# Transformer layer with forget-gate attention, paged key-value cache, and MLP

A Trainium2 kernel in raw Bass, and a series of changes to it. Each change is traced through the code, then its result is given.

The kernel runs one layer over a 512-token prompt plus eight short sample sequences whose past keys and values sit in cache pages. Weights arrive through `w_raw`, are split into `w_hi` on the scalar engine and `w_lo` on the vector engine, and are multiplied on the tensor engine into PSUM accumulators. Prompt attention walks `NU` = 64 units, one per head and 128-row query tile: scores land in a PSUM bank, the vector engine adds the gate bias and finds the row maximum, the scalar engine takes the exponential with its row sum, and GpSimd normalises one of four `probs` slots. Cached sequences are woven into the same unit loop at `PAGE_SLOT` and `SEQ_SLOT` positions. Each engine has its own instruction stream, and counting semaphores order every exchange between them.

## The inputs

The reference program's inputs, by name, type and shape:

~~~text
x_prompt: float32 [1, 512, 2048]
x_sample: float32 [8, 4, 2048]
cache_k: float32 [1, 80, 128, 4, 128]
cache_v: float32 [1, 80, 128, 4, 128]
cache_logf: float32 [1, 80, 128, 16]
page_table: int32 [8, 8]
attn_norm: float32 [1, 2048]
w_qkv: float32 [1, 2048, 3072]
q_norm: float32 [1, 128]
k_norm: float32 [1, 128]
w_fgate: float32 [1, 2048, 16]
b_fgate: float32 [1, 16]
w_o: float32 [1, 2048, 2048]
mlp_norm: float32 [1, 2048]
w_up: float32 [1, 2048, 8192]
w_down: float32 [1, 8192, 2048]
~~~

## The kernel

This version passes the check below. Parts that the changes do not touch are left out, as marked.

~~~python
from contextlib import ExitStack
import concourse.bass as bass
from concourse import mybir
F32 = mybir.dt.float32
F32R = mybir.dt.float32r
I32 = mybir.dt.int32
ACT = mybir.ActivationFunctionType
ALU = mybir.AluOpType
AX = mybir.AxisListType
P = 128
BIG = 1.0e30
def fox_layer(nc, x_prompt, x_sample, cache_k, cache_v, cache_logf, page_table, attn_norm, w_qkv, q_norm,
              k_norm, w_fgate, b_fgate, w_o, mlp_norm, w_up, w_down,
              y_prompt, y_sample, nk_prompt, nv_prompt, nf_prompt, nk_sample, nv_sample, nf_sample):
    _, SEQ, D = x_prompt.shape
    NB, DS, _ = x_sample.shape
    _, NPOOL, PAGE, NKV, HD = cache_k.shape
    NH = cache_logf.shape[3]
    NPG = page_table.shape[1]
    DFF = w_up.shape[2]
    GRP = NH // NKV
    NS = NB * DS
    T = SEQ + NS
    HALF = T // 2
    QT = SEQ // P
    TT = QT + 1
    KC = D // P
    UC = 8
    FB = UC
    NBLK = DFF // P // FB
    KVC = NKV * HD
    SCALE = float(HD) ** -0.5
    EPS = 1e-6
    PAST = NPG * PAGE
    R = 32
    RQ = GRP * DS
    NU = NH * QT
    NPS = 4
    TURN_LAG, VALUE_LAG = 3, 4
    PAGE_SLOT = [1 + n * 13 // 16 for n in range(NB * NPG)]
    SEQ_SLOT = [PAGE_SLOT[NPG * b + NPG - 1] + 1 for b in range(NB)]
    assert PAGE == P and HD == P and SEQ == 4 * P and HALF * 4 <= 2048 and NPG == 8 and KC == 2 * UC
    assert NH == 16 and GRP == 4 and NB == 8 and NKV * R == P and NPG * NH == P
    with ExitStack() as ctx:
        def sem(name):
            return ctx.enter_context(nc.semaphore(name))
        base = -(-nc.sbuf_base // 64) * 64
        top = [base]
        def at(name, shape, dt, offset=None):
            n = 4
            for s in shape[1:]:
                n *= s
            if offset is None:
                offset = top[0]
                top[0] += -(-n // 64) * 64
            return nc.alloc_sbuf_tensor_at(name, shape, dt, offset=offset), offset, offset + n
# ... lines 57 to 77 left out
        eps_t, _, _ = at("eps_t", [P, 1], F32)
        g_attn, _, _ = at("g_attn", [P, KC], F32)
        g_mlp, _, _ = at("g_mlp", [P, KC], F32)
        g_kq, _, _ = at("g_kq", [P, NKV + NH], F32)
        g_qk1, _, _ = at("g_qk1", [P, 2], F32)
        bf, _, _ = at("bf", [NH, 1], F32)
        pages, _, _ = at("pages", [1, NB * NPG], I32)
        tokc, _, _ = at("tokc", [P, TT, NH], F32)
        nmax, _, _ = at("nmax", [P, NPS], F32)
        rsum, _, _ = at("rsum", [P, NPS], F32)
        rinv, _, _ = at("rinv", [P, NPS], F32)
        pg_off, _, _ = at("pg_off", [P, NB], F32)
        new_sum, _, _ = at("new_sum", [P, NB, DS], F32)
        new_key, _, _ = at("new_key", [P, NB, DS], F32)
        new_q, _, _ = at("new_q", [P, NB], F32)
        s_ckn, _, _ = at("s_ckn", [P, 2, DS], F32)
        s_cq, _, _ = at("s_cq", [P, 2, 1], F32)
        s_nmax, _, _ = at("s_nmax", [P, 2, 1], F32)
        s_nbias, _, _ = at("s_nbias", [P, 2, 1], F32)
# ... lines 97 to 128 left out
        v_tok, _, o = at("v_tok", [P, QT, KVC], F32, w_raw_at)
        assert o <= w_raw_at + 4 * 2 * UC * P
        probs, _, o = at("probs", [P, NPS, SEQ], F32, w_hi_at)
        assert o <= w_lo_at
        c_row, _, o = at("c_row", [P, 2, SEQ], F32, w_lo_at)
        pT, _, o = at("pT", [P, 2, SEQ], F32, o)
        assert o <= w_lo_end
        c_dec, _, o = at("c_dec", [P, 2, PAST], F32, tmp_a_at)
        assert o <= tmp_c_at
        spT, _, _ = at("spT", [P, NPG, P], F32, tmp_c_at)
        lf_page, _, _ = at("lf_page", [P, NB * NPG, NH], F32, kq_at + 4 * T * (NKV + NH - 4))
        c_pg, _, _ = at("c_pg", [P, NB, PAGE], F32, kq_at + 4 * T * (NKV + NH - 2))
        ps = ctx.enter_context(nc.psum_tensor("ps", [P, 8, 512], F32))
        psf = ps[:, :, :].rearrange("p b n -> p (b n)")
        c_rows = nc.dram_tensor("c_rows", [NH, SEQ], F32).ap()
        c_cache = nc.dram_tensor("c_cache", [NB, NH, NPG, PAGE], F32).ap()
        SCORE_BANK, PT_BANK, OUT_BANK, SEQ_BANK = 2, 4, 5, 6
        def unit_of(u):
            return u // QT, u % QT, (u % QT + 1) * P
        NEW_SLOT = [s + (s % QT == QT - 1) for s in SEQ_SLOT]
        MIX_SLOT = SEQ_SLOT[NB - 1] + 6
        def kv_move(n):
            src = ps[:, SEQ_BANK + n % 2, :]
            if n == 4:
                return v_new[:], src[0:NS]
            if n == 9:
                return k_tok[0:NS, QT, :], src[0:NS]
            dst = v_tok[:, :, n * P:(n + 1) * P] if n < 4 else k_tok[:, 0:QT, (n - 5) * P:(n - 4) * P]
            return dst, src.rearrange("p (t d) -> p t d", d=P)
        def pages_of(slot):
            return [n for n in range(NB * NPG) if PAGE_SLOT[n] == slot]
        def seq_at(slot, lag):
            return [b for b in range(NB) if SEQ_SLOT[b] + lag == slot]
        def halves(ap):
            return ap.rearrange("p (a n) -> p a n", a=2)
        def acc(slot, rows=P):
            return ps[0:rows, 2 * slot:2 * slot + 2, 0:HALF]
# ... lines 166 to 182 left out
        w_hi_made = sem("w_hi_made")
        w_lo_made = sem("w_lo_made")
        unit_used = sem("unit_used")
        acc_free = [sem("acc_free0"), sem("acc_free1")]
        f_chain = sem("f_chain")
        f_exp = sem("f_exp")
        f_turned = sem("f_turned")
        tokc_made = sem("tokc_made")
        c_stored = sem("c_stored")
        head_ssq = sem("head_ssq")
        head_sq = sem("head_sq")
        head_lo = sem("head_lo")
        head_std = sem("head_std")
        head_rec = sem("head_rec")
        head_done = sem("head_done")
        lf_loaded = sem("lf_loaded")
        kv_turned = sem("kv_turned")
        kv_act = sem("kv_act")
        kv_dve = sem("kv_dve")
        kv_stored = sem("kv_stored")
        lf_stored = sem("lf_stored")
        csum_done = sem("csum_done")
        csum_evac = sem("csum_evac")
        new_chain = sem("new_chain")
        new_spread = sem("new_spread")
        c_loaded = [sem("c_loaded0"), sem("c_loaded1")]
        cdiag_made = sem("cdiag_made")
        score_done = sem("score_done")
        biased = sem("biased")
        max_made = sem("max_made")
        exp_made = sem("exp_made")
        rinv_made = sem("rinv_made")
        normed = sem("normed")
        p_turned = sem("p_turned")
        pT_act = sem("pT_act")
        pT_dve = sem("pT_dve")
        pv_done = sem("pv_done")
        out_evac = sem("out_evac")
        page_loaded = [sem(f"page_loaded{i}") for i in range(8)]
# ... lines 222 to 253 left out
        U_V, U_K, U_Q, U_O, U_M = 2, 10, 18, 50, 82
        T_V, T_K, T_Q, T_O, T_M = 1, 5, 9, 25, 41
        BLK_U, BLK_T = 32, 24
# ... lines 257 to 264 left out
        def k_slot(p):
            return k_low[:, p, :] if p < 4 else k_high[:, p - 4, :]
        def page_numbers(engine, b):
            return [engine.value_load(pages[0:1, b * NPG + p:b * NPG + p + 1], min_val=0, max_val=NPOOL - 1)
                    for p in range(NPG)]
        block = ctx.enter_context(nc.Block())
        @block.sync
        def _(sp):
            def load_unit(i, k, src):
                if not isinstance(i, int) or 4 * i + k >= 4:
                    sp.wait_ge(w_lo_made, 4 * i + (k - 3))
                sp.dma_start(w_raw[:, k % 4, :, 0:src.shape[2]], src).then_inc(w_loaded[k % 4], 16)
            def cols(view, half, col):
                return view[:, half * UC:(half + 1) * UC, col:col + P] if isinstance(col, int) else \
                    view[:, half * UC:(half + 1) * UC, bass.ds(col, P)]
# ... lines 280 to 301 left out
            for n in range(2, NKV):
                for half in range(2):
                    u = U_V + 2 * n + half
                    load_unit(u // 4, u % 4, cols(w_qkv_v, half, D + KVC + n * P))
            for n in range(NKV):
                for half in range(2):
                    u = U_K + 2 * n + half
                    load_unit(u // 4, u % 4, cols(w_qkv_v, half, D + n * P))
                if n == 0:
                    sp.wait_ge(f_chain, 5)
                    sp.dma_start(c_rows, cT[:, 0:SEQ]).then_inc(c_stored, 16)
            with sp.Fori(0, NH // 2) as i:
                for k in range(4):
                    load_unit(i + (U_Q + k) // 4, (U_Q + k) % 4, cols(w_qkv_v, k % 2, i * (2 * P) + (k // 2) * P))
            for u in range(U_O, U_O + 2):
                k = u - U_O
                load_unit(u // 4, u % 4, cols(w_o_v, k % 2, (k // 2) * P))
            def load_c_row(n):
                if n >= 2:
                    sp.wait_ge(biased, QT * (n - 1))
                sp.dma_start(c_row[:, n % 2, :], c_rows[n:n + 1, :].rearrange("o s -> (o s)").partition_broadcast(P)
                             ).then_inc(c_loaded[n % 2], 16)
            def load_k_page(b, p, reg):
                if b:
                    sp.wait_ge(k_turned, (b - 1) * NPG + p + 1)
                sp.dma_start(k_slot(p), kp[bass.ds(reg, 1)].rearrange("o p f -> p (o f)")
                             ).then_inc(page_loaded[p], 16)
            def load_v_page(b, p, reg):
                if b >= 2 and p == 0:
                    sp.wait_ge(s_pv, b - 1)
                sp.dma_start(v_page[:, b % 2, p, :], vp[bass.ds(reg, 1)].rearrange("o p f -> p (o f)")
                             ).then_inc(v_loaded[b % 2], 16)
            def load_c_dec(b):
                if b >= 2:
                    sp.wait_ge(s_logit, 2 * (b - 1))
                for g in range(NKV):
                    rows = c_cache[b, g * GRP:(g + 1) * GRP].rearrange("h n p -> h (n p)")
                    sp.dma_start(c_dec[g * R:g * R + RQ, b % 2, :],
                                 rows.unsqueeze(1).to_broadcast([GRP, DS, PAST])).then_inc(cdec_loaded[b % 2], 16)
            sp.wait_ge(pages_loaded, 16)
            ahead = page_numbers(sp, 0)
            sp.wait_ge(c_stored, 16)
            sp.wait_ge(kv_turned, 1)
            load_c_row(0)
# ... lines 346 to 353 left out
            for u in range(NU):
# ... lines 355 to 381 left out
                for b in seq_at(u, 1):
                    if b + 2 < NB:
                        load_c_dec(b + 2)
            sp.wait_ge(pv_done, NU)
            for u in range(U_O + 2, U_O + 6):
                k = u - U_O
# ... lines 388 to 419 left out
        def _(pool):
            nc.gpsimd.memset(ident[:], 0.0).then_inc(const_made, 1)
            nc.gpsimd.memset(ones[:], 1.0).then_inc(const_made, 1)
            nc.gpsimd.memset(causal[:], 0.0).then_inc(const_made, 1)
            nc.gpsimd.memset(eps_t[:], EPS).then_inc(const_made, 1)
            pool.wait_ge(const_made, 4)
            nc.gpsimd.affine_select(out=ident[:], in_=ident[:], compare_op=ALU.not_equal, fill=1.0, base=0,
                                    pattern=[[-1, P]], channel_multiplier=1).then_inc(const_made, 1)
            nc.gpsimd.affine_select(out=tri[:], in_=ones[:], compare_op=ALU.is_ge, fill=0.0, base=0,
                                    pattern=[[1, P]], channel_multiplier=-1).then_inc(const_made, 1)
            nc.gpsimd.affine_select(out=causal[:], in_=causal[:], compare_op=ALU.is_ge, fill=BIG, base=0,
                                    pattern=[[-1, P]], channel_multiplier=1).then_inc(const_made, 1)
            nc.gpsimd.memset(earlier[:], 0.0).then_inc(const_made, 1)
            nc.gpsimd.affine_select(out=own[:], in_=ones[:, 0:NB * NB].rearrange("p (a b) -> p a b", a=NB),
                                    compare_op=ALU.is_equal, fill=0.0, base=0,
                                    pattern=[[1, NB], [-1, NB]], channel_multiplier=0).then_inc(const_made, 1)
            nc.gpsimd.affine_select(out=expand[:].rearrange("p (g h i) -> p g h i", g=NKV, i=DS),
                                    in_=ones[0:NH, :].rearrange("p (g h i) -> p g h i", g=NKV, i=DS),
                                    compare_op=ALU.is_equal, fill=0.0, base=0,
                                    pattern=[[-GRP, NKV], [-1, R // DS], [0, DS]], channel_multiplier=1
# ... lines 440 to 453 left out
            pool.wait_ge(const_loaded, 16 * 4)
            nc.gpsimd.tensor_copy(g_kq[:, 0:NKV], g_qk1[:, 0:1].to_broadcast([P, NKV])).then_inc(gains_made, 1)
            nc.gpsimd.tensor_copy(g_kq[:, NKV:NKV + NH], g_qk1[:, 1:2].to_broadcast([P, NH])).then_inc(gains_made, 1)
            def load_cached_gates(a, b):
                with pool.Fori(a, b) as i:
# ... lines 459 to 464 left out
            def add_squares(n):
                for c in range(1, KC):
                    pool.wait_ge(sq_made, KC * n + c + 1)
                    if n or c > 1:
                        pool.wait_ge(sq_added, (KC - 1) * n + c - 1)
                    nc.gpsimd.tensor_tensor(tmp_c[:, 0, :], tmp_c[:, 0, :], tmp_b[:, c % 2, :], ALU.add
                                            ).then_inc(sq_added, 1)
# ... lines 472 to 479 left out
            def diagonal(n):
                pool.wait_ge(c_loaded[n % 2], 16 * (n // 2 + 1))
                if n >= 2:
                    pool.wait_ge(biased, QT * (n - 1))
                nc.gpsimd.tensor_tensor(c_diag[:, n % 2], c_row[:, n % 2].rearrange("p (t s) -> p t s", s=P),
                                        causal[:].unsqueeze(1).to_broadcast([P, QT, P]), ALU.add
                                        ).then_inc(cdiag_made, 1)
            def normalise(u):
                n, t, w = unit_of(u)
                pool.wait_ge(rinv_made, u + 1)
                nc.gpsimd.tensor_scalar(probs[:, u % NPS, 0:w], probs[:, u % NPS, 0:w], rinv[:, u % NPS:u % NPS + 1],
                                        None, ALU.mult).then_inc(normed, 1)
            def pack(b):
                c0 = SEQ + DS * b
                if b >= 2:
                    pool.wait_ge(new_scored, b - 1)
                nc.gpsimd.tensor_copy(q_pack[:, b % 2, :, 0:RQ].rearrange("p g (h i) -> p g h i", i=DS),
                                      kq[:, NKV:NKV + NH, c0:c0 + DS].rearrange("p (g h) i -> p g h i", g=NKV))
                nc.gpsimd.tensor_copy(k_pack[:, b % 2], kq[:, 0:NKV, c0:c0 + DS]).then_inc(q_packed, 1)
            diagonal(0)
            diagonal(1)
            for u in range(1, NU + 1):
# ... lines 502 to 504 left out
                if u == 2:
                    pool.wait_ge(head_done, NKV + NH)
                    nc.gpsimd.memset(c_dec[:], 0.0).then_inc(cdec_zeroed, 1)
                if u == 3:
                    pack(0)
# ... lines 510 to 515 left out
        def _(act):
            def split(i, k):
                act.wait_ge(w_loaded[k % 4], 16 * i + (k // 4) * 16 + 16)
                if not isinstance(i, int) or 4 * i + k >= 2:
                    act.wait_ge(unit_used, 4 * i + (k - 1))
                nc.scalar.copy(w_hi[:, k % 2], w_raw[:, k % 4]).then_inc(w_hi_made, 1)
            def gained_hi(gain, c):
                nc.scalar.activation(act_hi[:, c, :], xT[:, c, :], ACT.Identity, scale=gain[:, c:c + 1]
                                     ).then_inc(act_hi_made, 1)
# ... lines 525 to 537 left out
            def root_of_mean(n):
                act.wait_ge(ssq_ready, n + 1)
                nc.scalar.activation(halves(tmp_a[:, 0, :]), acc(2), ACT.Sqrt, bias=eps_t[:], scale=1.0 / D
                                     ).then_inc(std_ready, 1)
# ... lines 542 to 544 left out
            split(1, 0)
            act.wait_ge(f_chain, 3)
            nc.scalar.activation(fe[:], fz[:, 1, :], ACT.Exp).then_inc(f_exp, 1)
            act.wait_ge(f_exp, 1)
            nc.scalar.activation(fe[:], fe[:], ACT.Ln, bias=1.0).then_inc(f_exp, 1)
            split(1, 1)
            for u in range(U_V + 4, U_K + 2):
                split(u // 4, u % 4)
            def head_root(m):
                if not (isinstance(m, int) and m == 0):
                    act.wait_ge(head_done, m)
                act.wait_ge(head_ssq, m + 1)
                nc.scalar.activation(halves(tmp_c[:, 0, :]), acc(2), ACT.Sqrt, bias=eps_t[:], scale=1.0 / HD
                                     ).then_inc(head_std, 1)
            def kq_tile(i, k, u0, t0, m0, ahead=True):
                u, t, m = u0 + 2 * k, t0 + k, m0 + k
                first = isinstance(i, int) and m + 2 * i == 0
# ... lines 562 to 570 left out
                nc.scalar.copy(sq_hi[:], tmp_b[:, 0, :]).then_inc(head_sq, 1)
            act.wait_ge(c_stored, 16)
            nc.scalar.copy(ones_r[:], ones[:])
            for i in range(NKV // 2):
# ... lines 575 to 577 left out
                for k in range(2):
                    kq_tile(i, k, U_Q, T_Q, NKV)
            kq_tile(NH // 2 - 1, 0, U_Q, T_Q, NKV)
            kq_tile(NH // 2 - 1, 1, U_Q, T_Q, NKV, ahead=False)
            def take_kv(n):
                act.wait_ge(kv_turned, n + 1)
                nc.scalar.copy(*kv_move(n)).then_inc(kv_act, 1)
            def exps(u):
                n, t, w = unit_of(u)
                act.wait_ge(max_made, u + 1)
                nc.scalar.activation(probs[:, u % NPS, 0:w], probs[:, u % NPS, 0:w], ACT.Exp,
                                     bias=nmax[:, u % NPS:u % NPS + 1], accum_out=rsum[:, u % NPS:u % NPS + 1]
                                     ).then_inc(exp_made, 1)
            def take_pT(u):
                n, t, w = unit_of(u)
                act.wait_ge(p_turned, u + 1)
                if u >= 2:
                    act.wait_ge(pv_done, u - 1)
                nc.scalar.copy(pT[:, u % 2, 0:w], ps[:, PT_BANK, 0:w]).then_inc(pT_act, 1)
            def take_out(h):
                act.wait_ge(pv_done, 2 * h + 2)
                nc.scalar.copy(kq[:, NKV + h // 2, (h % 2) * 2 * P:(h % 2 + 1) * 2 * P], ps[:, OUT_BANK, 0:2 * P]
                               ).then_inc(out_evac, 1)
# ... lines 601 to 607 left out
            def s_exps(b):
                act.wait_ge(s_bias, b + 1)
                nc.scalar.activation(sprob[:, 0:PAST + DS], sprob[:, 0:PAST + DS], ACT.Exp,
                                     bias=s_nbias[:, b % 2], accum_out=s_rsum[:, b % 2]).then_inc(s_exp, 1)
            def take_spT(b):
                act.wait_ge(s_turned, b + 1)
                nc.scalar.copy(spT[:].rearrange("p n r -> p (n r)"), psf[:, SEQ_BANK * 512:(SEQ_BANK + 2) * 512]
                               ).then_inc(spT_made, 1)
            def mixed_hi(c):
                act.wait_ge(s_out, NB)
                act.wait_ge(out_evac, 2 * c + 2)
                nc.scalar.copy(act_hi[:, c, :], kq[:, NKV + c, :]).then_inc(mix_hi, 1)
# ... lines 620 to 623 left out
            for u in range(NU + VALUE_LAG):
# ... lines 625 to 642 left out
                if u == NU:
                    act.wait_ge(p_turned, NU - 2)
                    split(U_O // 4, U_O % 4)
            act.wait_ge(p_turned, NU)
            split((U_O + 1) // 4, (U_O + 1) % 4)
            mixed_hi(NH - 1)
            def o_tile(i, k, start):
                u, t = U_O + 2 * k, T_O + k
                split(i + (u + 2) // 4, (u + 2) % 4)
                split(i + (u + 3) // 4, (u + 3) % 4)
                o_square(i, k, start)
# ... lines 654 to 686 left out
            def up_tiles(j):
                with act.Fori(0, FB // 2) as i:
                    for k in range(2):
                        up_tile(j, i, k)
            def down_units(j, i, ks):
                for k in ks:
                    u = U_M + 2 * FB + k
                    split(j * (BLK_U // 4) + i + (u + 2) // 4, (u + 2) % 4)
# ... lines 695 to 701 left out
            def take_y(c):
                act.wait_ge(y_turned, c + 1)
                o = 2048 + 1024 * (c % 2)
                nc.scalar.copy(y_tok[:, 0:QT, c * P:(c + 1) * P], psf[:, o:o + SEQ].rearrange("p (t d) -> p t d", d=P)
                               ).then_inc(y_evac, 1)
                nc.scalar.copy(y_tok[0:NS, QT, c * P:(c + 1) * P], psf[0:NS, o + SEQ:o + SEQ + P]).then_inc(y_evac, 1)
            for k in range(2):
                down_units(NBLK - 1, KC // 4 - 1, [k])
# ... lines 710 to 714 left out
        def _(dve):
            def split(i, k):
                dve.wait_ge(w_hi_made, 4 * i + k + 1)
                nc.vector.tensor_tensor(w_lo[:, k % 2], w_raw[:, k % 4], w_hi[:, k % 2], ALU.subtract
                                        ).then_inc(w_lo_made, 1)
# ... lines 720 to 722 left out
            def gained_lo(n, gain, c):
                dve.wait_ge(act_hi_made, KC * n + c + 1)
                nc.vector.scalar_tensor_tensor(out=act_lo[:, c, :], in0=xT[:, c, :], scalar=gain[:, c:c + 1],
                                               in1=act_hi[:, c, :], op0=ALU.mult, op1=ALU.subtract
                                               ).then_inc(act_lo_made, 1)
            def rms_inverse(n):
                dve.wait_ge(std_ready, n + 1)
                nc.vector.reciprocal(rstd, tmp_a[:, 0, :]).then_inc(rstd_ready, 1)
                dve.wait_ge(rstd_ready, n + 1)
            def take_scaled(dst, t, u_done, rows=P):
                dve.wait_ge(unit_used, u_done)
                return nc.vector.tensor_tensor(halves(dst), acc(t % 2, rows), halves(rstd[0:rows]), ALU.mult)
# ... lines 735 to 758 left out
            dve.wait_ge(const_loaded, 16 * 4)
            nc.vector.tensor_scalar(fz[:, 0, :], fz[:, 0, :], bf[:, 0:1], None, ALU.add).then_inc(f_chain, 1)
            dve.wait_ge(f_chain, 1)
            nc.vector.tensor_scalar(fz[:, 1, :], fz[:, 0, :], 0.0, -2.0, ALU.max, ALU.mult).then_inc(f_chain, 1)
            dve.wait_ge(f_chain, 2)
            nc.vector.tensor_tensor(fz[:, 1, :], fz[:, 1, :], fz[:, 0, :], ALU.add).then_inc(f_chain, 1)
            split(1, 0)
            dve.wait_ge(f_exp, 2)
            nc.vector.scalar_tensor_tensor(out=lfT[:], in0=fz[:, 0, :], scalar=0.0, in1=fe[:],
                                           op0=ALU.min, op1=ALU.subtract).then_inc(f_chain, 1)
            dve.wait_ge(f_chain, 4)
            new_lf = lfT[:, SEQ:T].rearrange("p (b i) -> p b i", i=DS)
            new_c = cT[:, SEQ:T].rearrange("p (b i) -> p b i", i=DS)
            nc.vector.tensor_copy(new_c[:, :, 0], new_lf[:, :, 0]).then_inc(new_chain, 1)
            for n in range(1, DS):
                dve.wait_ge(new_chain, n)
                nc.vector.tensor_tensor(new_c[:, :, n], new_c[:, :, n - 1], new_lf[:, :, n], ALU.add
                                        ).then_inc(new_chain, 1)
            nc.vector.tensor_tensor_scan(cT[:, 0:SEQ], ones[0:NH, 0:1].to_broadcast([NH, SEQ]), lfT[:, 0:SEQ], 0.0,
                                         ALU.mult, ALU.add).then_inc(f_chain, 1)
            split(1, 1)
            def v_take(n):
                take_scaled(vT[:, n, :], T_V + n, U_V + 2 * n + 2).then_inc(acc_free[(T_V + n) % 2], 1)
            def v_tile(n):
                for u in range(U_V + 2 * n + 2, U_V + 2 * n + 4):
                    split(u // 4, u % 4)
                v_take(n)
            v_take(0)
            v_tile(1)
            dve.wait_ge(f_turned, 1)
# ... lines 789 to 793 left out
            nc.vector.tensor_tensor(new_key[:], new_sum[:], tok_mask[:].unsqueeze(1).to_broadcast([P, NB, DS]),
                                    ALU.add).then_inc(new_spread, 1)
            dve.wait_ge(new_spread, 2)
            nc.vector.tensor_tensor(new_sum[:], new_sum[:], tok_sel[:].unsqueeze(1).to_broadcast([P, NB, DS]),
                                    ALU.mult).then_inc(new_spread, 1)
            dve.wait_ge(new_spread, 3)
            nc.vector.tensor_reduce(new_q[:], new_sum[:], AX.X, ALU.add).then_inc(new_spread, 1)
            for n in range(2, NKV):
                v_tile(n)
            def norm_head(m, s):
# ... lines 804 to 810 left out
                nc.vector.scalar_tensor_tensor(out=dst, in0=tmp_a[:, s, :], scalar=gain, in1=tmp_c[:, 0, :],
                                               op0=ALU.mult, op1=ALU.mult).then_inc(head_done, 1)
            def kq_tile(i, k, u0, t0, m0, ahead=True):
                u, t, m = u0 + 2 * k, t0 + k, m0 + k
                if ahead:
# ... lines 816 to 823 left out
                dve.wait_ge(head_sq, 4 * i + (2 * m + 2))
                nc.vector.tensor_tensor(sq_lo[:], tmp_b[:, 0, :], sq_hi[:], ALU.subtract).then_inc(head_lo, 1)
            dve.wait_ge(gains_made, 3)
            dve.wait_ge(c_stored, 16)
            for i in range(NKV // 2):
                for k in range(2):
# ... lines 830 to 840 left out
                                    ).then_inc(csum_evac, 1)
            with dve.Fori(2, NH // 2 - 1) as i:
                for k in range(2):
                    kq_tile(i, k, U_Q, T_Q, NKV)
            kq_tile(NH // 2 - 1, 0, U_Q, T_Q, NKV)
            kq_tile(NH // 2 - 1, 1, U_Q, T_Q, NKV, ahead=False)
            def take_kv(n):
                dve.wait_ge(kv_turned, n + 1)
                nc.vector.tensor_copy(*kv_move(n)).then_inc(kv_dve, 1)
            def bias_and_max(u):
                n, t, w = unit_of(u)
                s, bank = u % NPS, SCORE_BANK + u % 2
                dve.wait_ge(score_done, u + 1)
                if u >= NPS:
                    dve.wait_ge(p_turned, u - NPS + 1)
                if t:
                    nc.vector.scalar_tensor_tensor(out=probs[:, s, 0:t * P], in0=ps[:, bank, 0:t * P], scalar=SCALE,
                                                   in1=c_row[:, n % 2, 0:t * P], op0=ALU.mult, op1=ALU.subtract)
                else:
                    dve.wait_ge(cdiag_made, n + 1)
                for b in range(NB):
                    if NEW_SLOT[b] == u:
                        dve.wait_ge(s_small, b + 1)
                        nc.vector.scalar_tensor_tensor(out=sprob[:, PAST:PAST + DS], in0=ps[:, bank, SEQ - DS:SEQ],
                                                       scalar=SCALE, in1=s_ckn[:, b % 2], op0=ALU.mult, op1=ALU.subtract
                                                       ).then_inc(s_logit, 1)
                nc.vector.scalar_tensor_tensor(out=probs[:, s, t * P:w], in0=ps[:, bank, t * P:w], scalar=SCALE,
                                               in1=c_diag[:, n % 2, t], op0=ALU.mult, op1=ALU.subtract
                                               ).then_inc(biased, 1)
                dve.wait_ge(biased, u + 1)
                nc.vector.tensor_reduce(nmax[:, s:s + 1], probs[:, s, 0:w], AX.X, ALU.max, negate=True
                                        ).then_inc(max_made, 1)
            def invert(u):
                dve.wait_ge(exp_made, u + 1)
                nc.vector.reciprocal(rinv[:, u % NPS:u % NPS + 1], rsum[:, u % NPS:u % NPS + 1]).then_inc(rinv_made, 1)
            def take_pT(u):
                n, t, w = unit_of(u)
                dve.wait_ge(p_turned, u + 1)
                if u >= 2:
                    dve.wait_ge(pv_done, u - 1)
                nc.vector.tensor_copy(pT[:, u % 2, 0:w], ps[:, PT_BANK, 0:w]).then_inc(pT_dve, 1)
            def take_kT(n):
                b, p = n // NPG, n % NPG
                dve.wait_ge(k_turned, n + 1)
                if p % 4 == 1 and b:
                    dve.wait_ge(half_scored, 2 * b + p // 4 - 1)
                nc.vector.tensor_copy(kcT[:, p // 4, :, (p % 4) * P:(p % 4 + 1) * P],
                                      ps[:, 1, :].rearrange("p (g n) -> p g n", g=NKV)).then_inc(kcT_dve, 1)
            def s_biases(b):
                k = b % 2
                dve.wait_ge(cdec_loaded[k], 64 * (b // 2 + 1))
                c_end = c_dec[:, k, PAST - 1:PAST]
                nc.vector.tensor_scalar(s_ckn[:, k], new_key[:, b, :], c_end, None, ALU.add)
                nc.vector.tensor_tensor(s_cq[:, k], new_q[:, b:b + 1], c_end, ALU.add).then_inc(s_small, 1)
            def s_logits(b):
                k = b % 2
                dve.wait_ge(half_scored, 2 * b + 2)
                nc.vector.scalar_tensor_tensor(out=sprob[:, 0:PAST], in0=psf[:, SEQ_BANK * 512:SEQ_BANK * 512 + PAST],
                                               scalar=SCALE, in1=c_dec[:, k], op0=ALU.mult, op1=ALU.subtract
                                               ).then_inc(s_logit, 1)
            def s_maxima(b):
# ... lines 902 to 906 left out
                nc.vector.scalar_tensor_tensor(out=s_nbias[:, k], in0=s_nmax[:, k], scalar=s_cq[:, k], in1=s_cq[:, k],
                                               op0=ALU.subtract, op1=ALU.add).then_inc(s_bias, 1)
            def s_spread(b):
                dve.wait_ge(s_exp, b + 1)
                nc.vector.tensor_tensor(p_new[:].rearrange("p (b i) -> p b i", i=DS),
                                        sprob[:, PAST:PAST + DS].unsqueeze(1).to_broadcast([P, NB, DS]),
                                        own[:, b, :].unsqueeze(2).to_broadcast([P, NB, DS]), ALU.mult
                                        ).then_inc(s_pnew, 1)
                nc.vector.reciprocal(s_rinv[:, b % 2], s_rsum[:, b % 2])
            def take_new(b):
                dve.wait_ge(new_turned, b + 1)
                nc.vector.tensor_copy(p_newT[:], ps[0:NS, SEQ_BANK + 1, P:2 * P]).then_inc(p_newT_made, 1)
            def s_scale(b):
                dve.wait_ge(s_pv, b + 1)
                nc.vector.tensor_scalar(s_outr[:], ps[:, SEQ_BANK, 0:P], s_rinv[:, b % 2], None, ALU.mult
                                        ).then_inc(s_scaled, 1)
            def s_output(b):
                dve.wait_ge(s_outT, b + 1)
                c0 = SEQ + DS * b
                src = ps[:, SEQ_BANK + 1, 0:P].rearrange("p (g r) -> p g r", g=NKV)[:, :, 0:RQ]
                nc.vector.tensor_copy(kq[:, NKV:NKV + NH, c0:c0 + DS].rearrange("p (g h) i -> p g h i", g=NKV),
                                      src.rearrange("p g (h i) -> p g h i", i=DS)).then_inc(s_out, 1)
            def mixed_lo(c):
                dve.wait_ge(mix_hi, c + 1)
                nc.vector.tensor_tensor(act_lo[:, c, :], kq[:, NKV + c, :], act_hi[:, c, :], ALU.subtract
                                        ).then_inc(mix_lo, 1)
            take_kv(1)
            take_kv(3)
            for u in range(NU + VALUE_LAG):
                if 1 <= u <= NU:
                    invert(u - 1)
                for b in seq_at(u, 0):
                    s_biases(b)
                for b in seq_at(u, 4):
                    take_new(b)
                if u < NU:
                    bias_and_max(u)
                if u < 3:
                    take_kv(5 + 2 * u)
                if u == 0:
                    norm_head(NKV + NH - 1, 1)
                for n in pages_of(u):
                    if n % 2:
                        take_kT(n)
                for b in seq_at(u, 0):
                    s_logits(b)
                for b in seq_at(u, 1):
                    s_maxima(b)
                for b in seq_at(u, 2):
                    s_spread(b)
                if u >= TURN_LAG and u - TURN_LAG < NU and (u - TURN_LAG) % QT == 0:
                    take_pT(u - TURN_LAG)
                for b in seq_at(u, 4):
                    s_scale(b)
                for b in seq_at(u, 5):
                    s_output(b)
                for c in range(NH):
                    if u == max(MIX_SLOT + c // 2, QT * c + QT + VALUE_LAG):
                        mixed_lo(c)
                if u == NU:
                    split(U_O // 4, U_O % 4)
            dve.wait_ge(pv_done, NU)
            split((U_O + 1) // 4, (U_O + 1) % 4)
            mixed_lo(NH - 1)
            def o_tile(i, k):
                u, t = U_O + 2 * k, T_O + k
                split(i + (u + 2) // 4, (u + 2) % 4)
                split(i + (u + 3) // 4, (u + 3) % 4)
                o_add(i, k)
            def o_add(i, k):
                u, t = U_O + 2 * k, T_O + k
                dve.wait_ge(unit_used, 4 * i + u + 2)
                dst = xT[:, 2 * i + k, :] if isinstance(i, int) else \
                    xT[:, bass.ds(2 * i + k, 1), :].rearrange("p o t -> p (o t)")
                nc.vector.tensor_tensor(halves(dst), halves(dst), acc(t % 2), ALU.add).then_inc(acc_free[t % 2], 1)
            o_tile(0, 0)
            o_tile(0, 1)
# ... lines 984 to 993 left out
            def up_tile(j, i, k, first=False):
# ... lines 995 to 1001 left out
                nc.vector.scalar_tensor_tensor(out=halves(tmp_a[:, k, :]), in0=acc(t % 2), scalar=0.0, in1=halves(rstd),
                                               op0=ALU.max, op1=ALU.mult).then_inc(acc_free[t % 2], 1)
                dve.wait_ge(u_hi_made, j * FB + 2 * i + (k + 1))
                sl = lambda t: t[:, bass.ds(2 * i + k, 1), :].rearrange("p o t -> p (o t)")
                nc.vector.tensor_tensor(sl(u_lo), tmp_b[:, k, :], sl(u_hi), ALU.subtract).then_inc(u_lo_made, 1)
            def up_tiles(j, done=0):
                with dve.Fori(done, FB // 2) as i:
                    for k in range(2):
                        up_tile(j, i, k)
            def down_tiles(j):
                with dve.Fori(0, KC // 4) as i:
                    for k in range(4):
                        down_tile(j, i, k)
            def down_tile(j, i, k, ahead=True):
                u, t = U_M + 2 * FB + k, T_M + FB + k
                if ahead:
                    split(j * (BLK_U // 4) + i + (u + 2) // 4, (u + 2) % 4)
                dve.wait_ge(unit_used, j * BLK_U + 4 * i + (u + 1))
                dst = xT[:, bass.ds(4 * i + k, 1), :].rearrange("p o t -> p (o t)") if not isinstance(i, int) \
                    else xT[:, 4 * i + k, :]
                nc.vector.tensor_tensor(halves(dst), halves(dst), acc(t % 2), ALU.add).then_inc(acc_free[t % 2], 1)
            for k in range(2):
                up_tile(0, 0, k, first=k == 0)
# ... lines 1025 to 1036 left out
        def _(pe):
# ... lines 1038 to 1048 left out
            def column_sums(src, out, signal):
                for a in range(2):
                    ins = pe.matmul(out[:, a, :], ones[:], src[:, a * HALF:(a + 1) * HALF], start=True, stop=True)
                ins.then_inc(signal, 1)
            def unit(i, k, out, hi, lo, first, last, chunk_waits=None):
                pe.wait_ge(w_lo_made, 4 * i + k + 1)
                s = k % 2
                for c in range(UC):
                    if chunk_waits is not None:
                        chunk_waits(c)
                    for a in range(2):
# ... lines 1060 to 1066 left out
                return ins
            def model_tile(i, u, t, waits=None, between=None, wait_acc=True):
                if wait_acc:
                    pe.wait_ge(acc_free[t % 2], i + t // 2)
                out = acc(t % 2)
                for half in range(2):
                    uu = u + half
                    unit(i + uu // 4, uu % 4, out, lambda c: act_hi[:, half * UC + c, :],
                         lambda c: act_lo[:, half * UC + c, :], half == 0, half == 1,
                         None if waits is None else (lambda c: waits(half * UC + c)))
                    if half == 0 and between is not None:
                        between()
            def norm_waits(n):
                def waits(c):
                    pe.wait_ge(act_lo_made, KC * n + c + 1)
                return waits
            model_tile(0, 0, 0, waits=norm_waits(0), wait_acc=False)
            pe.wait_ge(sq_added, KC - 1)
            column_sums(tmp_c[:, 0, :], acc(2), ssq_ready)
            def turn_gates():
                pe.wait_ge(const_made, 11 + NPG - 1)
                pe.wait_ge(f_chain, 5)
                pe.wait_ge(new_chain, DS)
                for n, (t0, w) in enumerate(token_tiles):
                    pe.transpose(ps[0:w, 6, n * NH:(n + 1) * NH], lfT[:, t0:t0 + w], ident[0:NH, 0:NH])
                pe.matmul(ps[:, 7, 0:NS], expand[:], cT[:, SEQ:T], start=True, stop=True).then_inc(f_turned, 1)
            for i in range(NKV // 2):
                for k in range(2):
                    u, t = U_V + 2 * k, T_V + k
                    model_tile(i, u, t, wait_acc=not (i == 0 and k == 0), between=turn_gates if 2 * i + k == 1 else None)
            def head_sums(i, m):
                t = T_K + m
# ... lines 1099 to 1106 left out
            def kq_tile(i, k, u0, t0, m0):
                u, t, m = u0 + 2 * k, t0 + k, m0 + k
                first = isinstance(i, int) and m + 2 * i == 0
                model_tile(i, u, t, between=None if first else (lambda: head_sums(i, m - 1)))
# ... lines 1111 to 1124 left out
            pe.wait_ge(csum_evac, 1)
            pe.matmul(ps[:, 6, 0:NB], earlier[:], c_pg[:, :, PAGE - 1], start=True, stop=True).then_inc(csum_done, 1)
            with pe.Fori(2, NH // 2) as i:
                for k in range(2):
                    kq_tile(i, k, U_Q, T_Q, NKV)
            def turn_kv(n):
                if n >= 2:
                    pe.wait_ge(kv_dve if n % 2 else kv_act, n // 2)
                out = ps[:, SEQ_BANK + n % 2, :]
                if n in (4, 9):
# ... lines 1135 to 1206 left out
            def turn_sprob(b):
                pe.wait_ge(s_pnew, b + 1)
                for p in range(NPG):
                    ins = pe.transpose(psf[:, SEQ_BANK * 512 + p * P:SEQ_BANK * 512 + (p + 1) * P],
                                       sprob[:, p * PAGE:(p + 1) * PAGE], ident[:])
                ins.then_inc(s_turned, 1)
# ... lines 1213 to 1226 left out
            def turn_out(b):
                pe.wait_ge(s_scaled, b + 1)
                pe.transpose(ps[:, SEQ_BANK + 1, 0:P], s_outr[:], ident[:]).then_inc(s_outT, 1)
# ... lines 1230 to 1306 left out
_INS = ["x_prompt", "x_sample", "cache_k", "cache_v", "cache_logf", "page_table", "attn_norm", "w_qkv", "q_norm",
        "k_norm", "w_fgate", "b_fgate", "w_o", "mlp_norm", "w_up", "w_down"]
def kernel(**inputs):
# ... lines 1310 to 1315 left out
    for name in _INS:
        a = _np.ascontiguousarray(inputs[name])
        arrays[f"in_{name}"] = a
        args.append(nc.dram_tensor(f"in_{name}", a.shape, _mybir.dt.from_np(a.dtype), kind="ExternalInput").ap())
# ... lines 1320 to 1324 left out
    for i, shape in enumerate(outs):
        args.append(nc.dram_tensor(f"out_{i}", shape, F32, kind="ExternalOutput").ap())
# ... lines 1327 to 1330 left out
~~~

## The check

Each version is built for the chip and then run in the instruction-level simulator with its race detector on. The run must end, and the outputs must be finite and agree with the reference within bounds. A version can fail by a data race (a PSUM bank conflict among them), a semaphore race, a deadlock, NaN or inf, wrong values, a read of memory that it has not written, or a refusal by the build. The simulator fills memory that was never written with NaN and refuses most reads of bytes that still belong to an earlier tile.

## Change 1, to the kernel above

~~~diff
--- before.py
+++ after.py
@@ -38,6 +38,7 @@
     NPS = 4
     TURN_LAG, VALUE_LAG = 3, 4
     PAGE_SLOT = [1 + n * 13 // 16 for n in range(NB * NPG)]
+    LATE = NU - 2 * QT
     SEQ_SLOT = [PAGE_SLOT[NPG * b + NPG - 1] + 1 for b in range(NB)]
     assert PAGE == P and HD == P and SEQ == 4 * P and HALF * 4 <= 2048 and NPG == 8 and KC == 2 * UC
     assert NH == 16 and GRP == 4 and NB == 8 and NKV * R == P and NPG * NH == P
@@ -84,6 +85,7 @@
         pages, _, _ = at("pages", [1, NB * NPG], I32)
         tokc, _, _ = at("tokc", [P, TT, NH], F32)
         nmax, _, _ = at("nmax", [P, NPS], F32)
+        rmin, _, _ = at("rmin", [P, NPS], F32)
         rsum, _, _ = at("rsum", [P, NPS], F32)
         rinv, _, _ = at("rinv", [P, NPS], F32)
         pg_off, _, _ = at("pg_off", [P, NB], F32)
@@ -135,6 +137,11 @@
         assert o <= w_lo_end
         c_dec, _, o = at("c_dec", [P, 2, PAST], F32, tmp_a_at)
         assert o <= tmp_c_at
+        late_probs, _, o = at("late_probs", [P, NPS, SEQ], F32, vT_at)
+        assert o <= vT_at + 4 * NKV * T
+        late_row, _, o = at("late_row", [P, 2, SEQ], F32, tmp_a_at)
+        late_pT, _, o = at("late_pT", [P, 2, SEQ], F32, o)
+        assert o <= tmp_c_at
         spT, _, _ = at("spT", [P, NPG, P], F32, tmp_c_at)
         lf_page, _, _ = at("lf_page", [P, NB * NPG, NH], F32, kq_at + 4 * T * (NKV + NH - 4))
         c_pg, _, _ = at("c_pg", [P, NB, PAGE], F32, kq_at + 4 * T * (NKV + NH - 2))
@@ -142,7 +149,13 @@
         psf = ps[:, :, :].rearrange("p b n -> p (b n)")
         c_rows = nc.dram_tensor("c_rows", [NH, SEQ], F32).ap()
         c_cache = nc.dram_tensor("c_cache", [NB, NH, NPG, PAGE], F32).ap()
-        SCORE_BANK, PT_BANK, OUT_BANK, SEQ_BANK = 2, 4, 5, 6
+        SCORE_BANK, PAGE_BANK, PT_BANK, OUT_BANK, SEQ_BANK = 0, 2, 4, 5, 6
+        def row_of(n):
+            return c_row[:, n % 2] if n < LATE // QT else late_row[:, n % 2]
+        def probs_of(u):
+            return probs[:, u % NPS] if u < LATE else late_probs[:, u % NPS]
+        def pT_of(u):
+            return pT[:, u % 2] if u < LATE else late_pT[:, u % 2]
         def unit_of(u):
             return u // QT, u % QT, (u % QT + 1) * P
         NEW_SLOT = [s + (s % QT == QT - 1) for s in SEQ_SLOT]
~~~

The change allocates rmin and overlays late_probs, late_row and late_pT, defines LATE, PAGE_BANK and three selector functions, and sets SCORE_BANK to 0. Two things are to be checked: whether the regions from vT_at and tmp_a_at hold the new overlays within their asserted ends, and whether the banks SCORE_BANK + u % 2 are free of other live data, including the ps[:, 1, :] that take_kT reads.

`late_probs` takes 4 × 512 × 4 = 8192 bytes per partition at `vT_at`; with `NKV` = 4 its bound is 16·(512 + `NS`) bytes, which is larger. `late_row` and `late_pT` take 4096 bytes each at `tmp_a_at`, together the 8192 that `c_dec` already fills below `tmp_c_at`. All three overlays fit.

`bias_and_max` reads bank `SCORE_BANK + u % 2`, now 0 or 1. Unit 1 has `t` = 1, so its first `scalar_tensor_tensor` reads `ps[:, 1, 0:128]` after `score_done` reaches 2. `PAGE_SLOT[1]` is 1 + 13 // 16 = 1, so later in that iteration `take_kT(1)` waits for `k_turned` and copies `ps[:, 1, :]`, where the tensor engine puts page 1's transposed keys.

Turned before unit 1's scores, the page would be overwritten before that copy. Turned after them, it can be written while the vector engine reads the scores: `score_done` covers nothing issued later, and the diff edits no engine block, so the waits remain those written for scores in banks 2 and 3. The Trainium skill's PSUM page states that such a pair on one bank and quadrant collides without arbitration.

Verdict: it fails with a data race.

Result: the version failed with a data race.

~~~text
PsumBankConflict: PSUM bank conflict (core 0): DVE READ(ps) and the earlier PE WRITE(ps) both use PSUM bank 1, partitions 0-31, and nothing orders them: the earlier instruction is PE instruction #2623 and engine DVE is only synchronized with PE instructions through #2607. Two engines may not access one 2048-byte PSUM bank within the same 32-partition quadrant at the same time, reads included and whether or not their bytes overlap (here partitions 0-127 on PE and 0-127 on DVE): the bank is one single-ported RAM per partition and the hardware does not arbitrate. On trn2 the NEFF runs to completion and NRT reports TRAINIUM_NC_ERROR_TYPE_PSUM_COLLISION (NRT_EXEC_COMPLETED_WITH_ERR, code 1004), a colliding read can return corrupted data and a colliding Activation or DVE write is mostly dropped; measured for every pairing of a PE write, an Activation read or write and a DVE read or write in one block, clean across quadrants and across banks. Order the two with a semaphore wait, or put them on different banks. (neuron-cc's scheduler fences such pairs, in a pass concourse does not run; Tile serializes the accesses to each PSUM bank.)
[cut]
~~~

## Change 2, to the kernel above

~~~diff
--- before.py
+++ after.py
@@ -935,10 +935,6 @@
             for u in range(NU + VALUE_LAG):
                 if 1 <= u <= NU:
                     invert(u - 1)
-                for b in seq_at(u, 0):
-                    s_biases(b)
-                for b in seq_at(u, 4):
-                    take_new(b)
                 if u < NU:
                     bias_and_max(u)
                 if u < 3:
@@ -956,6 +952,8 @@
                     s_spread(b)
                 if u >= TURN_LAG and u - TURN_LAG < NU and (u - TURN_LAG) % QT == 0:
                     take_pT(u - TURN_LAG)
+                for b in seq_at(u, 3):
+                    take_new(b)
                 for b in seq_at(u, 4):
                     s_scale(b)
                 for b in seq_at(u, 5):
~~~

The change takes the s_biases call out of the vector engine's unit loop and moves take_new from lag 4, ahead of bias_and_max, to lag 3, after take_pT. Two things are to be checked: whether new_turned can reach b + 1 at take_new's new place without needing later vector work, and whether s_small reaches b + 1 for each wait in bias_and_max.

`s_spread(b)` writes `p_new` at lag 2, and `take_new(b)` now stands at lag 3, so the vector work behind the turned block precedes it. `SEQ_SLOT[0]` is `PAGE_SLOT[7] + 1` = (1 + 91 // 16) + 1 = 7, which puts `take_new(0)` at `u` = 10. What happens at `u` = 7 and 8 comes first.

`s_small` is incremented inside `s_biases`, and the diff removes its call. `NEW_SLOT[0]` is 7 + 1 = 8, because 7 % 4 equals 3, so `bias_and_max(8)` would wait for `s_small` to reach 1 with no increment coming. That is a real fault, but iteration 7 is met before it.

`s_biases(b)` also held `dve.wait_ge(cdec_loaded[k], 64 * (b // 2 + 1))`. `load_c_dec(0)` fills `c_dec[:, 0]` with four DMAs of 16 increments, 64 in all. At `u` = 7 `s_logits(0)` reads `c_dec[:, k]` as `in1` after waiting only for `half_scored` to reach 2, which counts scoring and not those DMAs. The read is unordered against the DMA writes: a data race.

Verdict: it fails with a data race.

Result: the version failed with a data race.

~~~text
RaceCondition: Single-core race (core 0)
READ(c_dec_118) without proper synchronization with prior op WRITE(c_dec_118) that updates cdec_loaded0 to 16, but this READ only waited on cdec_loaded0 >= 0. The prior op is SDMA packets on HWDGE queue of SP (qSPDynamicHW) engines 0,1,2,3 (#90 on engine 0).
Prior Instruction I-452 :  SP DMACopy wait:S[cdec_zeroed]>=1 out=[dt.float32@c_dec_118_set:[[2048, 16], [1, 1], [1, 1024]]] in=[dt.float32@c_cache_set:[[1024, 4], [0, 4], [1, 1024]]] queue=qSPDynamicHW mode=Copy oob_is_err=True cce_op=AluOpType.bypass single_packet=False ant_dge_precooked=False  update:S[cdec_loaded0]+=16
[cut]
~~~

## Change 3, to the kernel above

~~~diff
--- before.py
+++ after.py
@@ -84,6 +84,7 @@
         pages, _, _ = at("pages", [1, NB * NPG], I32)
         tokc, _, _ = at("tokc", [P, TT, NH], F32)
         nmax, _, _ = at("nmax", [P, NPS], F32)
+        rmin, _, _ = at("rmin", [P, NPS], F32)
         rsum, _, _ = at("rsum", [P, NPS], F32)
         rinv, _, _ = at("rinv", [P, NPS], F32)
         pg_off, _, _ = at("pg_off", [P, NB], F32)
@@ -189,6 +190,7 @@
         f_turned = sem("f_turned")
         tokc_made = sem("tokc_made")
         c_stored = sem("c_stored")
+        c_scaled = sem("c_scaled")
         head_ssq = sem("head_ssq")
         head_sq = sem("head_sq")
         head_lo = sem("head_lo")
@@ -209,7 +211,7 @@
         cdiag_made = sem("cdiag_made")
         score_done = sem("score_done")
         biased = sem("biased")
-        max_made = sem("max_made")
+        row_min = sem("row_min")
         exp_made = sem("exp_made")
         rinv_made = sem("rinv_made")
         normed = sem("normed")
@@ -308,8 +310,8 @@
                     u = U_K + 2 * n + half
                     load_unit(u // 4, u % 4, cols(w_qkv_v, half, D + n * P))
                 if n == 0:
-                    sp.wait_ge(f_chain, 5)
-                    sp.dma_start(c_rows, cT[:, 0:SEQ]).then_inc(c_stored, 16)
+                    sp.wait_ge(c_scaled, 1)
+                    sp.dma_start(c_rows, fe[:, 0:SEQ]).then_inc(c_stored, 16)
             with sp.Fori(0, NH // 2) as i:
                 for k in range(4):
                     load_unit(i + (U_Q + k) // 4, (U_Q + k) % 4, cols(w_qkv_v, k % 2, i * (2 * P) + (k // 2) * P))
@@ -427,7 +429,7 @@
                                     pattern=[[-1, P]], channel_multiplier=1).then_inc(const_made, 1)
             nc.gpsimd.affine_select(out=tri[:], in_=ones[:], compare_op=ALU.is_ge, fill=0.0, base=0,
                                     pattern=[[1, P]], channel_multiplier=-1).then_inc(const_made, 1)
-            nc.gpsimd.affine_select(out=causal[:], in_=causal[:], compare_op=ALU.is_ge, fill=BIG, base=0,
+            nc.gpsimd.affine_select(out=causal[:], in_=causal[:], compare_op=ALU.is_ge, fill=-BIG, base=0,
                                     pattern=[[-1, P]], channel_multiplier=1).then_inc(const_made, 1)
             nc.gpsimd.memset(earlier[:], 0.0).then_inc(const_made, 1)
             nc.gpsimd.affine_select(out=own[:], in_=ones[:, 0:NB * NB].rearrange("p (a b) -> p a b", a=NB),
@@ -584,8 +586,8 @@
                 nc.scalar.copy(*kv_move(n)).then_inc(kv_act, 1)
             def exps(u):
                 n, t, w = unit_of(u)
-                act.wait_ge(max_made, u + 1)
-                nc.scalar.activation(probs[:, u % NPS, 0:w], probs[:, u % NPS, 0:w], ACT.Exp,
+                act.wait_ge(biased, u + 1)
+                nc.scalar.activation(probs[:, u % NPS, 0:w], probs[:, u % NPS, 0:w], ACT.Exp, scale=-1.0,
                                      bias=nmax[:, u % NPS:u % NPS + 1], accum_out=rsum[:, u % NPS:u % NPS + 1]
                                      ).then_inc(exp_made, 1)
             def take_pT(u):
@@ -776,6 +778,8 @@
                                         ).then_inc(new_chain, 1)
             nc.vector.tensor_tensor_scan(cT[:, 0:SEQ], ones[0:NH, 0:1].to_broadcast([NH, SEQ]), lfT[:, 0:SEQ], 0.0,
                                          ALU.mult, ALU.add).then_inc(f_chain, 1)
+            dve.wait_ge(f_chain, 5)
+            nc.vector.tensor_scalar(fe[:, 0:SEQ], cT[:, 0:SEQ], -1.0 / SCALE, None, ALU.mult).then_inc(c_scaled, 1)
             split(1, 1)
             def v_take(n):
                 take_scaled(vT[:, n, :], T_V + n, U_V + 2 * n + 2).then_inc(acc_free[(T_V + n) % 2], 1)
@@ -847,29 +851,31 @@
             def take_kv(n):
                 dve.wait_ge(kv_turned, n + 1)
                 nc.vector.tensor_copy(*kv_move(n)).then_inc(kv_dve, 1)
-            def bias_and_max(u):
+            def logits(u):
                 n, t, w = unit_of(u)
                 s, bank = u % NPS, SCORE_BANK + u % 2
                 dve.wait_ge(score_done, u + 1)
                 if u >= NPS:
                     dve.wait_ge(p_turned, u - NPS + 1)
-                if t:
-                    nc.vector.scalar_tensor_tensor(out=probs[:, s, 0:t * P], in0=ps[:, bank, 0:t * P], scalar=SCALE,
-                                                   in1=c_row[:, n % 2, 0:t * P], op0=ALU.mult, op1=ALU.subtract)
-                else:
-                    dve.wait_ge(cdiag_made, n + 1)
                 for b in range(NB):
                     if NEW_SLOT[b] == u:
                         dve.wait_ge(s_small, b + 1)
                         nc.vector.scalar_tensor_tensor(out=sprob[:, PAST:PAST + DS], in0=ps[:, bank, SEQ - DS:SEQ],
                                                        scalar=SCALE, in1=s_ckn[:, b % 2], op0=ALU.mult, op1=ALU.subtract
                                                        ).then_inc(s_logit, 1)
-                nc.vector.scalar_tensor_tensor(out=probs[:, s, t * P:w], in0=ps[:, bank, t * P:w], scalar=SCALE,
-                                               in1=c_diag[:, n % 2, t], op0=ALU.mult, op1=ALU.subtract
+                if t:
+                    nc.vector.tensor_tensor_reduce(out=probs[:, s, 0:t * P], in0=ps[:, bank, 0:t * P],
+                                                   in1=c_row[:, n % 2, 0:t * P], scale=-SCALE, scalar=BIG,
+                                                   op0=ALU.add, op1=ALU.min, accum_out=rmin[:, s:s + 1]
+                                                   ).then_inc(row_min, 1)
+                    dve.wait_ge(row_min, u - n)
+                else:
+                    dve.wait_ge(cdiag_made, n + 1)
+                nc.vector.tensor_tensor_reduce(out=probs[:, s, t * P:w], in0=ps[:, bank, t * P:w],
+                                               in1=c_diag[:, n % 2, t], scale=-SCALE,
+                                               scalar=rmin[:, s:s + 1] if t else BIG,
+                                               op0=ALU.add, op1=ALU.min, accum_out=nmax[:, s:s + 1]
                                                ).then_inc(biased, 1)
-                dve.wait_ge(biased, u + 1)
-                nc.vector.tensor_reduce(nmax[:, s:s + 1], probs[:, s, 0:w], AX.X, ALU.max, negate=True
-                                        ).then_inc(max_made, 1)
             def invert(u):
                 dve.wait_ge(exp_made, u + 1)
                 nc.vector.reciprocal(rinv[:, u % NPS:u % NPS + 1], rsum[:, u % NPS:u % NPS + 1]).then_inc(rinv_made, 1)
@@ -940,7 +946,7 @@
                 for b in seq_at(u, 4):
                     take_new(b)
                 if u < NU:
-                    bias_and_max(u)
+                    logits(u)
                 if u < 3:
                     take_kv(5 + 2 * u)
                 if u == 0:
~~~

The change stores the gate prefix in c_rows scaled by -1.0 / SCALE through fe, and replaces bias_and_max with logits, which fuses biasing with a running minimum of negated logits. Two things are to be checked: whether fe is free when the scaled prefix is written and keeps it until c_stored, and whether row_min reaches u - n exactly when rmin for unit u is complete.

The scalar engine writes `fe` twice, by Exp and Ln, taking `f_exp` to 2. The vector engine waits for that 2, and the instruction making `lfT` reads `fe` and raises `f_chain` to 4, which is waited for. The scan raises it to 5, and `dve.wait_ge(f_chain, 5)` precedes the scaled write. Both earlier users of `fe` are therefore finished and `cT` is complete. The DMA into `c_rows` waits for `c_scaled`, and the scalar and vector engines both wait for `c_stored` at 16 before their `kq_tile` loops.

`row_min` rises once per unit with `t` nonzero. Among units 0 to `u`, `n + 1` have `t` = 0, leaving (`u` + 1) − (`n` + 1) = `u − n`. The wait therefore passes only after this unit's first reduction, and `rmin[:, s:s + 1]` is ready as the second one's `scalar`.

With `c_rows` holding −c / SCALE, the factor `-SCALE` yields c − SCALE·score, the negated logit. Its minimum is the negated maximum, which `exps` uses as bias with `scale=-1.0`. A masked entry becomes +SCALE·BIG, so its exponential is zero. `biased` now marks both `probs` and `nmax` complete.

Verdict: it passes the check.

Result: the version passed the check.

## Change 4, on top of change 3

~~~diff
--- before.py
+++ after.py
@@ -857,6 +857,11 @@
                 dve.wait_ge(score_done, u + 1)
                 if u >= NPS:
                     dve.wait_ge(p_turned, u - NPS + 1)
+                if t:
+                    nc.vector.scalar_tensor_tensor(out=probs[:, s, 0:t * P], in0=ps[:, bank, 0:t * P], scalar=SCALE,
+                                                   in1=c_row[:, n % 2, 0:t * P], op0=ALU.mult, op1=ALU.subtract)
+                else:
+                    dve.wait_ge(cdiag_made, n + 1)
                 for b in range(NB):
                     if NEW_SLOT[b] == u:
                         dve.wait_ge(s_small, b + 1)
~~~

The change adds to logits, ahead of the sprob step, a scalar_tensor_tensor writing probs[:, s, 0:t * P] when t is nonzero, and a cdiag_made wait otherwise. Two things are to be checked: whether c_row and the score bank remain valid for the added read, and whether the added write of probs is ordered against the tensor_tensor_reduce write of the same bytes.

The buffer `c_row[:, n % 2]` is replaced by `load_c_row(n + 2)` only after `biased` reaches `QT * (n + 1)`, which counts every unit of head `n`. `cdiag_made`, awaited at `t` = 0, follows the row's load through `diagonal`. The score bank is filled by `score_done` at `u + 1`, and `biased` for this unit comes later in the function. The added read has valid inputs, and the extra `cdiag_made` wait only repeats one already there.

Take `u` = 1, where `t` = 1 and `s` = 1. The added `scalar_tensor_tensor` writes `probs[:, 1, 0:128]` and carries no `then_inc`. `NEW_SLOT[0]` is 8, so the `sprob` loop issues nothing here. The next vector instruction is the `tensor_tensor_reduce` whose `out` is again `probs[:, s, 0:t * P]`.

`dve.wait_ge(row_min, u - n)` stands after that reduction and counts only reductions. No wait lies between the two writes. The Trainium skill's VectorE page calls the drain between vector operations a start-to-start gap, not a data-visibility fence, so two unsynchronised writes hit the same 512 bytes per partition.

Verdict: it fails with a data race.

Result: the version failed with a data race.

~~~text
RaceCondition: Single-core race (core 0)
WRITE(probs_116) without proper synchronization with prior op WRITE(probs_116) which is DVE instruction #202, but this WRITE is only synchronized with DVE instructions through #199.
Prior Instruction I-3647 : DVE TensorScalarPtr wait:S[score_done]>=2 out=[dt.float32@probs_116_set+512:[[2048, 128], [1, 128]]] in=[dt.float32@ps_set+1536:[[4096, 128], [1, 128]], 0.08838834764831845, dt.float32@c_row_117_set:[[1024, 128], [1, 128]]] op0=AluOpType.mult reverse0=False op1=AluOpType.subtract reverse1=False apply_transpose=False is_tensor_scalar_addr=False is_scalar_tensor_tensor=True is_tensor_tensor_scan=False negate_second_output=False 
[cut]
~~~
